# A change to a kernel

A Trainium2 kernel in raw Bass. Each change is traced through the code before it is run; then its result is given, and at the end why.

## The inputs

From the reference program:

~~~python
D_MODEL = 1024
BATCH = 1
SEQ = 512
DEPTH = 2
DEC_BATCH = 8
DEC_SEQ = 8
PAST_LEN = 1024
PAGE_SIZE = 128
N_A_LAYERS = DEPTH // 2
N_B_LAYERS = DEPTH - N_A_LAYERS
D_FF = 2816
CONV_WIDTH = 31
CONV_INNER = D_MODEL
GROUPS = ((128, 1), (512, 4), (2048, 16))
N_GROUPS = 3
HEADS_PER_GROUP = 8
HEAD_DIM = 64
ATTN_WIDTH = HEADS_PER_GROUP * HEAD_DIM
Q_WIDTH = N_GROUPS * ATTN_WIDTH
KV_WIDTH = N_GROUPS * 2 * ATTN_WIDTH
N_BUCKETS = 32
MAX_DISTANCE = 2048
QBLOCK = 128
EPS = 1e-6
NEG_INF = -1e30
kernel_name = "yoco_conformer_dilated_attn_step"
_drawn_inputs = setup_inputs
def setup_inputs(seed: int = 0) -> dict:
    key = jax.random.key(seed)
    ks = jax.random.split(key, 24)
    def nrm(k, shape, scale):
        return jax.random.normal(k, shape, jnp.float32) * scale
    def buf(w):
        return min(w, PAST_LEN)
    kvshape = (2, HEADS_PER_GROUP, HEAD_DIM)
    return {
        "x_prompt": nrm(ks[0], (BATCH, SEQ, D_MODEL), 1.0),
        "x_sample": nrm(ks[1], (DEC_BATCH, DEC_SEQ, D_MODEL), 1.0),
        "state_conv": nrm(ks[2], (N_A_LAYERS, DEC_BATCH, CONV_WIDTH - 1, CONV_INNER), 0.5),
        "cache_kv_w128": nrm(ks[3], (DEC_BATCH, buf(GROUPS[0][0])) + kvshape, 1.0),
        "cache_kv_w512": nrm(ks[4], (DEC_BATCH, buf(GROUPS[1][0])) + kvshape, 1.0),
        "cache_kv_w2048": nrm(ks[5], (DEC_BATCH, buf(GROUPS[2][0])) + kvshape, 1.0),
        "norms": 1.0 + nrm(ks[6], (DEPTH, 3, D_MODEL), 0.02),
        "ffn_w_in": nrm(ks[7], (DEPTH, 2, D_MODEL, 2 * D_FF), D_MODEL ** -0.5),
        "ffn_w_out": nrm(ks[8], (DEPTH, 2, D_FF, D_MODEL), D_FF ** -0.5),
        "conv_w_pw1": nrm(ks[9], (N_A_LAYERS, D_MODEL, 2 * CONV_INNER), D_MODEL ** -0.5),
        "conv_b_pw1": nrm(ks[10], (N_A_LAYERS, 2 * CONV_INNER), 0.02),
        "conv_w_dw": nrm(ks[11], (N_A_LAYERS, CONV_WIDTH, CONV_INNER), CONV_WIDTH ** -0.5),
        "conv_b_dw": nrm(ks[12], (N_A_LAYERS, CONV_INNER), 0.02),
        "conv_ln_g": 1.0 + nrm(ks[13], (N_A_LAYERS, CONV_INNER), 0.02),
        "conv_ln_b": nrm(ks[14], (N_A_LAYERS, CONV_INNER), 0.02),
        "conv_w_pw2": nrm(ks[15], (N_A_LAYERS, CONV_INNER, D_MODEL), CONV_INNER ** -0.5),
        "conv_b_pw2": nrm(ks[16], (N_A_LAYERS, D_MODEL), 0.02),
        "norm_kv": 1.0 + nrm(ks[17], (D_MODEL,), 0.02),
        "w_kv": nrm(ks[18], (D_MODEL, KV_WIDTH), D_MODEL ** -0.5),
        "attn_w_q": nrm(ks[19], (N_B_LAYERS, D_MODEL, Q_WIDTH), D_MODEL ** -0.5),
        "attn_w_o": nrm(ks[20], (N_B_LAYERS, ATTN_WIDTH, D_MODEL), ATTN_WIDTH ** -0.5),
        "rel_bias": nrm(ks[21], (N_BUCKETS, N_GROUPS * HEADS_PER_GROUP), 0.5),
        "norm_final": 1.0 + nrm(ks[22], (D_MODEL,), 0.02),
    }
def setup_inputs(seed=0):
    import zlib
    import numpy as np
    out = dict(_drawn_inputs(seed))
    spreads = {}
    factors = {'conv_ln_g': 4.029,
     'conv_ln_b': 4.637,
     'conv_b_pw2': 2.859,
     'norm_kv': 8.162,
     'norm_final': 8.045}
    for name, (base, spread) in spreads.items():
        noise = np.random.default_rng([zlib.crc32(name.encode()), seed]).standard_normal(out[name].shape)
        drawn = base * np.exp(spread * noise) if base else spread * noise
        out[name] = __import__('jax').numpy.asarray(drawn.astype(out[name].dtype))
    for name, factor in factors.items():
        out[name] = (out[name] * factor).astype(out[name].dtype)
    return out
~~~

## The kernel

This version passes the check below. Parts that the changes do not touch are left out, as marked.

~~~python
import concourse.bass as bass
from concourse import mybir
import numpy as np
f32, f32r = mybir.dt.float32, mybir.dt.float32r
ALU, ACT, AX = mybir.AluOpType, mybir.ActivationFunctionType, mybir.AxisListType
P = 128
D, FF, SEQ, NB, NT = 1024, 2816, 512, 8, 8
SMP = NB * NT
TOK = SEQ + SMP
HALF = TOK // 2
KD, KF = D // P, FF // P
CW = 31
CD = 5
CP = KD - CD
HEADS, HD, AW = 8, 64, 512
PAIRS = HEADS * HD // P
# ... lines 17 to 28 left out
C1, C2, C0, CN = 0, 512, 1024, 1152
SC = CN + 3 * NT
# ... lines 31 to 46 left out
def bias_onehots():
# ... lines 48 to 74 left out
    rows = np.zeros((NT, P), np.float32)
# ... lines 76 to 80 left out
class Steps:
    def __init__(self, engine, sem):
        self.engine, self.sem, self.n, self.i, self.per = engine, sem, 0, None, 0
    def mark(self, instruction):
        instruction.then_inc(self.sem, 1)
        self.n += 1
    def wait(self, back=0):
        at = self.n - back
        self.engine.wait_ge(self.sem, at if self.i is None else self.i * self.per + at)
    def loop(self, i, per):
        self.i, self.per, self.start = i, per, self.n
    def end(self, times):
        assert self.n - self.start == self.per, (self.n - self.start, self.per)
        self.n, self.i = self.start + self.per * times, None
def trunk_program(nc, I, O):
    sb0 = (nc.sbuf_usable_end - nc.sbuf_bytes_remaining + 63) // 64 * 64
    at = [sb0]
    def place(name, shape, dt=f32):
        t = nc.alloc_sbuf_tensor_at(name, shape, dt, offset=at[0])
        at[0] += (int(np.prod(shape[1:])) * 4 + 31) // 32 * 32
        return t
    xT = place("xT", [P, KD, 2, HALF])
    hH = place("hH", [P, KD, 2, HALF], f32r)
    hL = place("hL", [P, KD, 2, HALF], f32r)
    wst = place("wst", [P, 4, SLOT])
    wH = place("wH", [P, 2, SLOT], f32r)
    wL = place("wL", [P, 2, SLOT], f32r)
    rstd = place("rstd", [P, 2, HALF])
    par = place("par", [P, KD, NPAR])
    ident = place("ident", [P, P])
    ones = place("ones", [P, P])
    ta = place("ta", [P, 2, HALF])
    tb = place("tb", [P, 2, HALF])
    eps = place("eps", [P, 1])
    rstdT = place("rstdT", [P, 8])
    void = place("void", [P, 1])
    A0 = at[0]
    def region(*what):
        at[0] = A0
        got = [place(*w) for w in what]
        assert at[0] <= A_END, (what, at[0] - A0)
        return got
    A_END = nc.sbuf_usable_end
    actH, actL = region(("actH", [P, KF, 2, HALF], f32r), ("actL", [P, KF, 2, HALF], f32r))
    xr, parR, relE, relq, E1, E2, Ebad, sel, selm, Rsb, sbias0 = region(
        ("xr", [P, TT, D]), ("parR", [NPAR, D]), ("relE", [33, 24]), ("relq", [P, 24]), ("E1", [33, R_LEN]),
        ("E2", [P, 2, SC]), ("Ebad", [NT, SC]), ("sel", [P, 2, 3, P]), ("selm", [NT, P]), ("Rsb", [24, R_LEN]),
        ("sbias0", [P, SC]))
    UW = 30 + SEQ + NB * (30 + NT)
# ... lines 130 to 133 left out
    c_end = at[0]
    at[0] = A0 + 2 * 384
    tS = place("tS", [P, 2, 4 * SMP])
    diagH, diagL, uH, uL = [], [], [], []
    for slot, base in enumerate((c_end - 2 * KD * TOK * 4, sb0 + KD * TOK * 4)):
        at[0] = base
        diagH.append(place(f"diagH{slot}", [P, CW, P], f32r))
        diagL.append(place(f"diagL{slot}", [P, CW, P], f32r))
        uH.append(place(f"uH{slot}", [P, 30 + SEQ], f32r))
        uL.append(place(f"uL{slot}", [P, 30 + SEQ], f32r))
    kvst, = region(("kvst", [P, 2, TT, AW]))
    qT, oT, kin, vin, bT, qc, kT, sP, pT, oS, stat = region(
# ... lines 146 to 154 stand in the diff
    at[0] = H0
    kTs, sS, ptS, sbias = (place("kTs", [P, PAIRS, SC]), place("sS", [P, SC]), place("ptS", [P, 10, P]),
                           place("sbias", [P, SC]))
    assert at[0] <= H0 + 2 * KD * TOK * 4
    at[0] = H0
    yg, yst = place("yg", [P, KD, 2, HALF]), place("yst", [P, 2, D])
    assert at[0] <= H0 + 2 * KD * TOK * 4
    ps = nc.alloc_psum_tensor("ps", [P, 8, 512], f32)
    def pair(p):
        return ps[:, 2 * p:2 * p + 2, 0:HALF]
    def tile(t, k):
        return t[:, k] if isinstance(k, int) else t[:, bass.ds(k, 1)].rearrange("p o a b -> p (o a) b")
    def tokens(t, k=None):
        return (t[:] if k is None else tile(t, k)).rearrange("p a b -> p (a b)")
    def column(k, row):
        return par[:, k:k + 1, row] if isinstance(k, int) else par[:, bass.ds(k, 1), row]
    rvec = nc.dram_tensor("rvec", (24, R_LEN), f32, kind="Internal").ap()
    sbd = nc.dram_tensor("sbd", (P, SC), f32, kind="Internal").ap()
    kvs = nc.dram_tensor("kvs", (TOK, 6 * AW), f32, kind="Internal").ap()
    kvs3 = kvs.rearrange("t (g x) -> (t g) x", g=3)
    names = """par_in x_in bias_in st_in rvec_out sbd_out sbias_in kv_out0 kv_out1 kv_copy cache_copy state_copy
        conv_out y_out w_h w_ready pe_chunk wo_even evac x_ready h_h h_ready sq_ready ss_done std_ready ssT_done
# ... lines 177 to 183 stand in the diff
    FB = {f"ffn{n}_in": KF * n for n in range(4)}
    HB, hn = {}, 0
    for name, k in (("ffn0_in", 8), ("pw1", 8), ("pw2", 8), ("ffn1_in", 8), ("kv", 8), ("ffn2_in", 8), ("q", 8),
                    ("wo", 4), ("ffn3_in", 8)):
        HB[name] = hn
        hn += k
    XV = dict(ffn0_in=0, pw1=1, ffn1_in=2, kv=3, ffn2_in=3, q=4, ffn3_in=5, final=6)
    GAIN = dict(ffn0_in=NORM, pw1=NORM + 1, ffn1_in=NORM + 2, kv=NORM_KV, ffn2_in=NORM + 3, q=NORM + 4,
                ffn3_in=NORM + 5, final=NORM_F)
    AFTER = dict(ffn0_out="pw1", pw2="ffn1_in", ffn1_out="kv", ffn2_out="q", wo="ffn3_in", ffn3_out="final")
    ROUND = dict(ffn0_in=1, pw1=2, ffn1_in=3, ffn2_in=4, q=5, ffn3_in=6)
    ROUNDT = dict(kv=1, final=2)
# ... lines 196 to 198 left out
    for n in range(4):
        w_view[f"ffn{n}_in"] = I["ffn_w_in"][n // 2, n % 2].rearrange("(k p) n -> p k n", p=P)
        w_view[f"ffn{n}_out"] = I["ffn_w_out"][n // 2, n % 2].rearrange("(k p) n -> p k n", p=P)
    w_view["pw1"] = I["conv_w_pw1"][0].rearrange("(k p) n -> p k n", p=P)
    w_view["pw2"] = I["conv_w_pw2"][0].rearrange("(k p) n -> p k n", p=P)
    w_view["kv"] = I["w_kv"].rearrange("(k p) n -> p k n", p=P)
    w_view["q"] = I["attn_w_q"][0].rearrange("(k p) n -> p k n", p=P)
    w_view["wo"] = I["attn_w_o"][0].rearrange("(k p) n -> p k n", p=P)
    def chunk_source(sp, ph, i, s):
        w = w_view[ph]
        def at_col(x):
            return x if isinstance(x, int) else sp.snap(x)
        if ph.endswith("_in") or ph == "pw1":
            half = FF if ph != "pw1" else D
            return w[:, :, bass.ds(at_col(i * 2 * P + s // 2 * P + s % 2 * half), P)]
        if ph.endswith("_out"):
            return w[:, s % 2 * (KF // 2):(s % 2 + 1) * (KF // 2), bass.ds(at_col(i * 2 * P + s // 2 * P), P)]
        if ph in ("pw2", "q"):
            return w[:, :, bass.ds(at_col(i * 4 * P + s * P), P)]
        if ph == "kv":
            return w[:, 2 * s:2 * s + 2, bass.ds(at_col(i * AW), AW)]
        return w[:, :, bass.ds(at_col(i * 8 * P + s * 2 * P), 2 * P)]
    @block.sync
    def _(sp):
        sp.dma_start(parR[NORM:NORM + 6, :], I["norms"].rearrange("a b n -> (a b) n")).then_inc(S["par_in"], 16)
        sp.dma_start(parR[NORM_KV:NORM_KV + 1, :], I["norm_kv"][None, :]).then_inc(S["par_in"], 16)
        sp.dma_start(parR[NORM_F:NORM_F + 1, :], I["norm_final"][None, :]).then_inc(S["par_in"], 16)
        sp.dma_start(parR[B_PW1:B_PW1 + 2, :], I["conv_b_pw1"].rearrange("a (b n) -> (a b) n", b=2)
                     ).then_inc(S["par_in"], 16)
        for row, name in ((B_DW, "conv_b_dw"), (LN_G, "conv_ln_g"), (LN_B, "conv_ln_b"), (B_PW2, "conv_b_pw2")):
            sp.dma_start(parR[row:row + 1, :], I[name]).then_inc(S["par_in"], 16)
        sp.dma_start(parR[W_DW:NPAR, :], I["conv_w_dw"][0]).then_inc(S["par_in"], 16)
        sp.dma_start(xr[:, 0:4, :], I["x_prompt"][0].rearrange("(k p) n -> p k n", p=P)).then_inc(S["x_in"], 16)
        sp.dma_start(xr[0:SMP, 4, :], I["x_sample"].rearrange("b t n -> (b t) n")).then_inc(S["x_in"], 16)
# ... lines 233 to 240 left out
        sp.dma_start(relE[0:32, :], I["rel_bias"]).then_inc(S["bias_in"], 16)
        for q in range(4):
            sp.dma_start(relq[32 * q:32 * q + 32, :], I["rel_bias"]).then_inc(S["bias_in"], 16)
        sp.dma_start(E1[:], I["onehot"]).then_inc(S["bias_in"], 16)
        sp.dma_start(E2[:], I["onehot_sample"].rearrange("h p c -> p h c")).then_inc(S["bias_in"], 16)
        sp.dma_start(Ebad[:], I["unseen_sample"]).then_inc(S["bias_in"], 16)
        sp.dma_start(selm[:], I["unseen_rows"]).then_inc(S["bias_in"], 16)
# ... lines 248 to 250 left out
        def stream(ph, start=0):
# ... lines 252 to 255 left out
            else:
                with sp.Fori(start, n) as i:
# ... lines 258 to 262 left out
            chunk("pw1", 0, s)
        sp.wait_ge(S["pe_chunk"], CB["pw1"])
        sp.dma_start(stR[:], I["state_conv"][0].rearrange("(h b) t n -> (b t) h n", h=2)).then_inc(S["st_in"], 16)
        stream("pw1", 1)
        for ph in ("pw2", "ffn1_in", "ffn1_out", "kv", "ffn2_in", "ffn2_out", "q", "wo"):
            stream(ph)
        sp.wait_ge(S["rvec_out"], 16)
        sp.wait_ge(S["sbd_out"], 16)
        sp.wait_ge(S["kv_out0"], 16 * 6)
# ... lines 272 to 278 stand in the diff
                for kv, dst, sem in ((0, kin, "k_in"), (1, vin, "v_in")):
                    if kv and j and not g:
                        sp.wait_ge(S["pv_done"], 8 * j)
                    src = kvs[0:SEQ, (2 * g + kv) * AW + j * P:(2 * g + kv) * AW + (j + 1) * P]
                    src = src.rearrange("(k p) n -> p k n", p=P) if g == 0 else src.rearrange("(a r) n -> a r n", r=4)
                    sp.dma_start(dst[:, 4 * g:4 * g + 4, :], src).then_inc(S[sem], 16)
            if j:
                sp.wait_ge(S["s_evac"], 1 + 8 * j)
            for h2 in range(2):
                h = 2 * j + h2
                for g, (off, step, col, n) in enumerate(((0, 4, 0, T0W), (R0_LEN, 1, T0W, P),
                                                         (R0_LEN + R1_LEN, 1, T0W + P, P))):
                    src = bass.AP(rt, (8 * g + h) * R_LEN + off, [[step, P], [1, n]])
                    sp.dma_start(bT[:, h2, col:col + n], src).then_inc(S["b_in"], 16)
# ... lines 293 to 314 stand in the diff
        sp.wait_ge(S["cache_copy"], 16 * 24)
        sp.wait_ge(S["state_copy"], 16)
        sp.wait_ge(S["conv_out"], 16 * 9)
        for t in range(TT):
            sp.wait_ge(S["y_ready"], t + 1)
            if t < 4:
                sp.dma_start(O["y_prompt"][0, t * P:(t + 1) * P, :], yst[:, t % 2, :]).then_inc(S["y_out"], 16)
            else:
                sp.dma_start(O["y_sample"].rearrange("b t n -> (b t) n"), yst[0:SMP, t % 2, :]
# ... lines 324 to 326 left out
    def _(pool):
        me = Steps(pool, S["pool_self"])
        me.mark(nc.gpsimd.memset(ident[:], 0.0))
        me.wait()
        nc.gpsimd.affine_select(out=ident[:], in_=ident[:], compare_op=ALU.not_equal, fill=1.0, base=0,
                                pattern=[[-1, P]], channel_multiplier=1).then_inc(S["ident_ready"], 1)
        def squares(version):
            for k in range(KD):
                pool.wait_ge(S["x_ready"], KD * version + k + 1)
                if k == 0:
                    me.mark(nc.gpsimd.tensor_tensor(tokens(tb), tokens(xT, k), tokens(xT, k), ALU.mult))
                    continue
                me.mark(nc.gpsimd.tensor_tensor(tokens(ta), tokens(xT, k), tokens(xT, k), ALU.mult))
                me.wait()
                add = nc.gpsimd.tensor_tensor(tokens(tb), tokens(tb), tokens(ta), ALU.add)
                if k < KD - 1:
                    me.mark(add)
                    me.wait()
                else:
                    add.then_inc(S["sq_ready"], 1)
        def shift_cache(g, entries=range(NB), ph=None, start=0, every=0):
            for at_, b in enumerate(entries):
                if ph:
                    pool.wait_ge(S["pe_chunk"], CB[ph] + start + at_ * every)
                n = CACHE[g] - NT
                src = I[f"cache_kv_w{WIN[g]}"][b, NT:CACHE[g]].rearrange("t v h d -> t (v h d)")
                dst = O[f"kv{g}_sample"][b, 0:n].rearrange("t v h d -> t (v h d)")
                pool.dma_start(dst, src).then_inc(S["cache_copy"], 16)
# ... lines 355 to 359 left out
        pool.dma_start(O["conv_sample"][0, :, 0:CW - 1 - NT], I["state_conv"][0, :, NT:]).then_inc(S["state_copy"], 16)
        def diag_low(n):
            nc.gpsimd.tensor_tensor(diagL[n % 2][:], ident[:].rearrange("p (o c) -> p o c", o=1).broadcast_to([P, CW, P]),
                                    wdL[:, n, :].rearrange("p (k o) -> p k o", o=1).broadcast_to([P, CW, P]),
                                    ALU.mult).then_inc(S["diag_l"], 1)
# ... lines 365 to 368 left out
        def sample_taps(q):
# ... lines 370 to 383 left out
            for k in range(CW):
                if k < CW - 1:
                    if k:
                        me.wait()
                    product(k + 1)
                if k == 0:
                    me.wait(1)
                    nx = nc.gpsimd.tensor_tensor(
                        c, term(0), par[:, tiles, B_DW:B_DW + 1].broadcast_to([P, 4, SMP]), ALU.add)
                else:
                    me.wait(1 if k < CW - 1 else 0)
# ... lines 395 to 418 left out
        for n in range(6):
            pool.wait_ge(S["kv_evac"], 5 * n + 10)
            cols = slice(n * AW, (n + 1) * AW)
            out = S[f"kv_out{n % 2}"]
            pool.dma_start(kvs[0:SEQ, cols].rearrange("(k p) n -> p k n", p=P), kvst[:, n % 2, 0:4, :]).then_inc(out, 16)
            pool.dma_start(kvs[SEQ:TOK, cols], kvst[0:SMP, n % 2, 4, :]).then_inc(out, 16)
        pool.wait_ge(S["kv_out0"], 16 * 6)
        pool.wait_ge(S["kv_out1"], 16 * 6)
        for g in range(3):
            keep = min(WIN[g], SEQ)
            cols = slice(2 * g * AW, 2 * (g + 1) * AW)
            pool.dma_start(O[f"kv{g}_prompt"][0].rearrange("t v h d -> t (v h d)"), kvs[SEQ - keep:SEQ, cols]
                           ).then_inc(S["kv_copy"], 16)
            pool.dma_start(O[f"kv{g}_sample"][:, CACHE[g] - NT:].rearrange("b t v h d -> b t (v h d)"),
                           kvs[SEQ:TOK, cols].rearrange("(b t) n -> b t n", t=NT)).then_inc(S["kv_copy"], 16)
# ... lines 434 to 438 left out
    def _(act):
        me = Steps(act, S["act_self"])
        def split_high(c, s, size):
# ... lines 442 to 448 left out
            nc.scalar.copy(wH[:, s % 2, 0:size], wst[:, s, 0:size]).then_inc(S["w_h"], 1)
# ... lines 450 to 460 left out
        def std_tokens(ph):
            act.wait_ge(S["ssT_done"], ROUNDT[ph])
            nc.scalar.activation(rstdT[:, 0:4], ps[:, 6, 0:4], ACT.Sqrt, scale=1.0 / D, bias=eps[:, 0:1])
            nc.scalar.activation(rstdT[0:SMP, 4:5], ps[0:SMP, 6, 4:5], ACT.Sqrt, scale=1.0 / D,
                                 bias=eps[0:SMP, 0:1]).then_inc(S["stdT_ready"], 1)
        def ffn_in(ph):
            std(ph)
            n = CHUNKS[ph] // 4
            def body(i, last):
                for u in range(2):
# ... lines 471 to 474 left out
                    nc.scalar.activation(ta[:], ta[:], ACT.Silu).then_inc(S["silu_done"], 1)
                    split_high(i * 4 + (CB[ph] + 2 * u + 3), (2 * u + 3) % 4, size)
                    act.wait_ge(S["act_in"], f + (FB[ph] + 1))
                    nc.scalar.copy(tile(actH, f), tb[:]).then_inc(S["act_h"], 1)
# ... lines 479 to 499 left out
        for n, (a, b) in enumerate(((C1, C2), (C2, C0), (C0, SC))):
            nc.scalar.copy(sbias0[:, a:b], ps[:, 5 + n, 0:b - a]).then_inc(S["b_ev"], 1)
# ... lines 502 to 506 left out
        nc.scalar.copy(wdH[:], par[:, CD:KD, W_DW:NPAR]).then_inc(S["wd_h"], 1)
# ... lines 508 to 511 left out
        def u_high(n):
            act.wait_ge(S["u_ready"], CD + n + 1)
            nc.scalar.copy(uH[n % 2][:], ucat[:, CD + n, 0:30 + SEQ]).then_inc(S["uh_ready"], 1)
        def conv_out(n):
            act.wait_ge(S["conv_mm"], n + 1)
            nc.scalar.activation(tokens(cT, CD + n)[:, 0:SEQ], ps[:, 2 + n, :], ACT.Identity,
                                 bias=par[:, CD + n:CD + n + 1, B_DW]).then_inc(S["cp_ready"], 1)
        high = wdH[:].bitcast(f32)
        for ct in range(KD):
# ... lines 521 to 529 left out
            nc.scalar.activation(tb[:], tb[:], ACT.Sigmoid, bias=column(ct, B_PW1 + 1)).then_inc(S["glu_done"], 1)
# ... lines 531 to 542 left out
        for n in range(4):
            rows = 30 if n < 2 else SMP
# ... lines 545 to 547 left out
        for k in range(KD):
# ... lines 549 to 551 left out
            nc.scalar.activation((ta, tb)[k % 2][:], cT[:, k], ACT.Square).then_inc(S["csq_ready"], 1)
# ... lines 553 to 555 left out
        for k in range(KD):
            act.wait_ge(S["ln_in"], k + 1)
            me.mark(nc.scalar.activation(cT[:, k], cT[:, k], ACT.Silu, scale=par[:, k:k + 1, LN_G],
                                         bias=par[:, k:k + 1, LN_B]))
            me.wait()
            nc.scalar.copy(cH[:, k], cT[:, k]).then_inc(S["h_h"], 1)
# ... lines 562 to 568 left out
        std_tokens("kv")
        with act.Fori(0, 5) as i:
            for s in range(4):
                split_high(i * 4 + (CB["kv"] + 2 + s), (s + 2) % 4, SIZE["kv"])
        for s in range(4):
            split_high(CB["kv"] + 20 + 2 + s, (s + 2) % 4, SIZE["kv"] if s < 2 else NEXT_SIZE["kv"])
# ... lines 575 to 584 left out
        with act.Fori(0, PAIRS) as j:
            act.wait_ge(S["kt_tr"], j + 1)
            nc.scalar.copy(kT[:, 2, :], ps[:, 2, :]).then_inc(S["kt_a"], 1)
            def exp(u):
                act.wait_ge(S["sm_ready"], j * 8 + (u + 1))
                o = u % 2
                nc.scalar.activation(sP[:, o, :], sP[:, o, :], ACT.Exp, bias=stat[:, u:u + 1],
                                     accum_out=stat[:, 8 + u:9 + u]).then_inc(S["p_ready"], 1)
            exp(0)
            exp(1)
            for u in range(8):
                act.wait_ge(S["pt_done"], j * 8 + (u + 1))
                if u >= 2:
                    act.wait_ge(S["pv_done"], j * 8 + (u - 1))
                nc.scalar.copy(pT[:, u % 2, :], ps[:, 4:6, :].rearrange("p a b -> p (a b)")[:, 0:768]
# ... lines 600 to 624 stand in the diff
        for m in range(KD):
            if m % 2 == 0:
                c = m // 2 + 2
                split_high(CB["wo"] + c, c % 4, SIZE["wo"] if c < 4 else NEXT_SIZE["wo"])
            gain_high("ffn3_in", m)
        ffn_in("ffn3_in")
        ffn_out("ffn3_out")
        std_tokens("final")
    @block.vector
    def _(dve):
        me = Steps(dve, S["dve_self"])
# ... lines 636 to 641 left out
        def gain_low(ph, k):
# ... lines 643 to 645 left out
            nc.vector.scalar_tensor_tensor(tile(hL, k), tile(xT, k), column(k, GAIN[ph]), tile(hH, k).bitcast(f32),
                                           ALU.mult, ALU.subtract).then_inc(S["h_ready"], 1)
# ... lines 648 to 651 left out
        def invert_std(ph):
            dve.wait_ge(S["std_ready"], ROUND[ph])
            me.mark(nc.vector.reciprocal(rstd[:], rstd[:]))
            me.wait()
        def ffn_in(ph):
# ... lines 657 to 659 left out
            def body(i, last):
                for u in range(2):
                    f = i * 2 + u
                    size = NEXT_SIZE[ph] if last and u else SIZE[ph]
# ... lines 664 to 671 left out
                    nc.vector.tensor_tensor(tb[:], ta[:], tb[:], ALU.mult).then_inc(S["act_in"], 1)
# ... lines 673 to 722 left out
        me.wait()
        dve.wait_ge(S["bias_in"], 16 * 9)
        for tg in range(2):
            for t4 in range(4):
                t = 4 * tg + t4
                q = slice(32 * t4, 32 * t4 + 32)
                dst = sel[q, tg, :, :].rearrange("p g (j x) -> p g j x", j=PAIRS)[:, :, :, t:t + NT + 1:NT]
# ... lines 730 to 748 left out
        def taps(n):
            for x in range(done[0], min(done[0] + n, CD * CW)):
# ... lines 751 to 755 left out
                else:
                    me.wait()
# ... lines 758 to 766 left out
        for ct in range(KD):
# ... lines 768 to 782 left out
            nc.vector.scalar_tensor_tensor(
                us[:, ct, :, 30:30 + NT], a[:, SEQ:TOK].rearrange("p (b t) -> p b t", b=NB), w,
                g[:, SEQ:TOK].rearrange("p (b t) -> p b t", b=NB), ALU.add, ALU.mult).then_inc(S["u_ready"], 1)
# ... lines 786 to 800 left out
        me.wait()
        dve.wait_ge(S["cc_ready"], KD)
        for k in range(KD):
            nc.vector.tensor_tensor(cT[:, k], cT[:, k], rstd[:], ALU.mult).then_inc(S["ln_in"], 1)
# ... lines 805 to 816 left out
        nc.vector.reciprocal(rstdT[0:SMP, 4:5], rstdT[0:SMP, 4:5]).then_inc(S["kv_evac"], 5)
        me.wait()
        dve.wait_ge(S["kv_evac"], 5)
        for n in range(6):
            for s in range(4):
                c = 4 * n + s + 2
                if s == 3:
                    if n >= 2:
                        dve.wait_ge(S[f"kv_out{n % 2}"], 32 * (n // 2))
                    dve.wait_ge(S["pe_chunk"], CB["kv"] + 4 * n + 4)
                    for t in range(TT):
                        r = P if t < 4 else SMP
                        nc.vector.tensor_scalar(kvst[0:r, n % 2, t, :], ps[0:r, t, :], rstdT[0:r, t:t + 1], None,
                                                ALU.mult).then_inc(S["kv_evac"], 1)
# ... lines 831 to 836 left out
        for c in range(12):
            split_low(CB["q"] + c + 2, (c + 2) % 4, SIZE["q"] if c < 10 else NEXT_SIZE["q"])
            dve.wait_ge(S["pe_chunk"], CB["q"] + c + 1)
            nc.vector.tensor_tensor(qT[:, c, :].rearrange("p (a b) -> p a b", a=2), pair((2 + c) % 4), rstd[:],
                                    ALU.mult).then_inc(S["evac"], 1)
        dve.wait_ge(S["evac"], MB["q"] + 12 + 4)
        nc.vector.memset(void[:], 0.0).then_inc(S["s_evac"], 1)
        qp = qT[:, :, 0:SEQ].rearrange("p (g j) (a r) -> p g j r a", g=3, r=4)
        def bias_max(j, u):
            r, h2, o = u // 2, u % 2, u % 2
# ... lines 847 to 849 left out
            nc.vector.scalar_tensor_tensor(sP[:, o, 0:SEQ], ps[:, 2 * o, :], HD ** -0.5,
                                           bT[:, h2, 3 - r:3 - r + SEQ], ALU.mult, ALU.add)
            nc.vector.scalar_tensor_tensor(sP[:, o, SEQ:768], ps[:, 2 * o + 1, 0:256], HD ** -0.5,
                                           bT[:, h2, T0W:], ALU.mult, ALU.add).then_inc(S["s_evac"], 1)
            dve.wait_ge(S["s_evac"], j * 8 + (u + 2))
            me.mark(nc.vector.reduce_max(stat[:, 16 + u:17 + u], sP[:, o, :], AX.X))
            me.wait()
            nc.vector.tensor_scalar(stat[:, u:u + 1], stat[:, 16 + u:17 + u], -1.0, None, ALU.mult
                                    ).then_inc(S["sm_ready"], 1)
        with dve.Fori(0, PAIRS) as j:
            me.loop(j, 16)
            for g in range(3):
                src = qp[:, g, bass.ds(j, 1)].rearrange("p o r a -> p (o r) a")
# ... lines 863 to 871 left out
            for u in range(8):
# ... lines 873 to 875 left out
                dve.wait_ge(S["pv_done"], j * 8 + (u + 1))
                me.mark(nc.vector.reciprocal(stat[:, 24 + u:25 + u], stat[:, 8 + u:9 + u]))
                me.wait()
                nc.vector.tensor_scalar(oS[:, u // 2, HD * o:HD * (o + 1)], ps[:, 6 + o, 0:HD],
                                        stat[:, 24 + u:25 + u], None, ALU.mult).then_inc(S["o_evac"], 1)
            dve.wait_ge(S["ot_done"], j + 1)
            ot = tokens(oT, j)[:, 0:SEQ].rearrange("p (a r) -> p r a", r=4)
            nc.vector.tensor_copy(ot, ps[:, 4, :].rearrange("p (r a) -> p r a", r=4)[:, :, ::-1]
                                  ).then_inc(S["ot_ready"], 1)
# ... lines 885 to 939 stand in the diff
        for m in range(KD):
            residual("wo", m, CB["wo"] + m // 2, m % 2, 1.0)
            if m % 2 == 1:
                c = m // 2 + 2
                split_low(CB["wo"] + c, c % 4, SIZE["wo"] if c < 4 else NEXT_SIZE["wo"])
            gain_low("ffn3_in", m)
        ffn_in("ffn3_in")
        ffn_out("ffn3_out")
        dve.wait_ge(S["stdT_ready"], 2)
        me.mark(nc.vector.reciprocal(rstdT[:, 0:4], rstdT[:, 0:4]))
        me.mark(nc.vector.reciprocal(rstdT[0:SMP, 4:5], rstdT[0:SMP, 4:5]))
        me.wait()
        me.wait(1)
        for t in range(TT):
# ... lines 954 to 957 left out
            nc.vector.tensor_scalar(yst[0:r, t % 2, :], ps[0:r, 2 * (t % 2):2 * (t % 2) + 2, :].rearrange(
                "p a b -> p (a b)"), rstdT[0:r, t:t + 1], None, ALU.mult).then_inc(S["y_ready"], 1)
    @block.tensor
    def _(pe):
# ... lines 962 to 969 left out
        def square_sum():
            for t in range(2):
                nx = nc.tensor.matmul(ps[:, 2 + t, 0:HALF], ones[:], tb[:, t, :], start=True, stop=True)
            return nx
        def square_sum_tokens():
            t_ = tokens(tb)
# ... lines 976 to 979 left out
        def in_phase(ph, squared=False):
            n, cb, mb = CHUNKS[ph] // 4, CB[ph], MB[ph]
            def body(i, first):
                for s in range(4):
# ... lines 984 to 993 left out
                    if first and s == 0 and not squared:
                        pe.wait_ge(S["sq_ready"], XV[ph] + 1)
# ... lines 996 to 1039 left out
        def sample_bias(out, a, b, g, step=1):
# ... lines 1041 to 1053 left out
        for k in range(KD):
# ... lines 1055 to 1060 left out
            if k == 0:
                pe.wait_ge(S["sq_ready"], XV["pw1"] + 1)
# ... lines 1063 to 1081 left out
        def mean_of(k, last=False):
# ... lines 1083 to 1130 left out
        pe.wait_ge(S["sq_ready"], XV["kv"] + 1)
        square_sum_tokens()
        for k in range(KD):
            pe.wait_ge(S["h_ready"], HB["kv"] + k + 1)
        hHf, hLf = hH[:].rearrange("p k a b -> p k (a b)"), hL[:].rearrange("p k a b -> p k (a b)")
        with pe.Fori(0, 6) as n:
            for s in range(4):
                pe.wait_ge(S["w_ready"], n * 4 + (CB["kv"] + s + 1))
# ... lines 1139 to 1155 left out
        with pe.Fori(0, PAIRS) as j:
            pe.wait_ge(S["k_in"], j * 48 + 48)
            pe.wait_ge(S["s_evac"], j * 8 + 1)
            for x in range(12):
                nx = nc.tensor.transpose(ps[:, x // 4, x % 4 * P:(x % 4 + 1) * P], kin[:, x, :], ident[:])
# ... lines 1161 to 1164 left out
            def scores(u):
                r, h2, o = u // 2, u % 2, u % 2
                q = slice(HD * h2, HD * (h2 + 1))
# ... lines 1168 to 1177 left out
            for u in range(8):
                r, h2, o = u // 2, u % 2, u % 2
                pe.wait_ge(S["p_ready"], j * 8 + (u + 1))
                for x in range(6):
                    nx = nc.tensor.transpose(ps[:, 4 + x // 4, x % 4 * P:(x % 4 + 1) * P],
                                             sP[:, o, x * P:(x + 1) * P], ident[:])
# ... lines 1184 to 1186 left out
                pe.wait_ge(S["pt_ready"], j * 8 + (u + 1))
                if u >= 2:
                    pe.wait_ge(S["o_evac"], j * 8 + (u - 1))
                for x in range(6):
                    v = vin[:, x if x < 4 else 4 * (x - 3) + r, HD * h2:HD * (h2 + 1)]
                    nx = nc.tensor.matmul(ps[:, 6 + o, 0:HD], pT[:, o, x * P:(x + 1) * P], v, start=x == 0,
                                          stop=x == 5)
                nx.then_inc(S["pv_done"], 1)
            pe.wait_ge(S["o_evac"], j * 8 + 8)
# ... lines 1196 to 1257 stand in the diff
            if m >= 2:
                pe.wait_ge(S["x_ready"], KD * XV["ffn3_in"] + m - 1)
            for k in range(PAIRS):
                if m == 0:
                    pe.wait_ge(S["h_ready"], HB["wo"] + k + 1)
                cols = slice(k * 2 * P + m % 2 * P, k * 2 * P + m % 2 * P + P)
                nx = split_mm(halves(m % 2), wH[:, s % 2, cols], wL[:, s % 2, cols], oH[:, k], oL[:, k], k == 0,
                              k == PAIRS - 1)
            nx.then_inc(S["wo_even" if m % 2 == 0 else "pe_chunk"], 1)
        in_phase("ffn3_in")
        out_phase("ffn3_out", "ffn3_in")
        pe.wait_ge(S["sq_ready"], XV["final"] + 1)
# ... lines 1270 to 1273 left out
        for t in range(TT):
# ... lines 1275 to 1277 left out
            for k in range(KD):
                nx = nc.tensor.transpose(ps[0:r, 2 * (t % 2) + k // 4, k % 4 * P:(k % 4 + 1) * P],
                                         ygf[:, k, t * P:t * P + r], ident[:])
            nx.then_inc(S["yt"], 1)
    block_cm.__exit__(None, None, None)
_OUTS = (("y_prompt", (1, SEQ, D)), ("y_sample", (NB, NT, D)), ("conv_prompt", (1, 1, CW - 1, D)),
         ("conv_sample", (1, NB, CW - 1, D)), ("kv0_prompt", (1, 128, 2, HEADS, HD)),
         ("kv0_sample", (NB, 128, 2, HEADS, HD)), ("kv1_prompt", (1, SEQ, 2, HEADS, HD)),
         ("kv1_sample", (NB, 512, 2, HEADS, HD)), ("kv2_prompt", (1, SEQ, 2, HEADS, HD)),
         ("kv2_sample", (NB, PAST, 2, HEADS, HD)))
# ... lines 1288 to 1299 left out
~~~

## The check

Each version is built for the chip and then run in the instruction-level simulator with its race detector on. The run must end, and the outputs must be finite and agree with the reference within bounds. A version can fail by a data race, a semaphore race, a deadlock, NaN or inf, wrong values, a read of memory that it has not written, or a refusal by the build. The simulator fills memory that was never written with NaN and refuses most reads of bytes that still belong to an earlier tile. The race detector takes semaphore waits and drains, with what follows from them, as order. Queue order serves between TensorE's matmuls and transposes, except in the row-tile case below; on another engine it does not order a compute instruction's write after an earlier compute instruction's read, whatever the distance. It also counts as data races, when nothing orders them, two engines on one PSUM bank and 32-partition quadrant, reads included; two matmuls from different row tiles of one tiling mode into one bank and quadrant; and two Pool instructions in which different Q7 cores both read or both write the same 16 partitions, the cores being counted from each operand's start partition. A wait on an engine's compute instruction covers its earlier compute instructions. Most reads of SBUF or PSUM bytes last written under another tensor's name are refused, padding included.

## Change 1, to the kernel above

~~~diff
--- before.py
+++ after.py
@@ -146,9 +146,13 @@
         ("qT", [P, 12, TOK]), ("oT", [P, PAIRS, 2, HALF]), ("kin", [P, 12, P]), ("vin", [P, 12, P]),
         ("bT", [P, 2, T0W + 2 * P]), ("qc", [P, 3, 4, P]), ("kT", [P, 3, SEQ]), ("sP", [P, 2, 768]),
         ("pT", [P, 2, 768]), ("oS", [P, 4, P]), ("stat", [P, 32]))
+    kcA = place("kcA", [P, 9, AW])
+    assert at[0] <= A_END
     at[0] = A0 + (12 * TOK + PAIRS * TOK) * 4
-    kc, vc = place("kc", [P, 9, AW]), place("vc", [P, 9, AW])
-    qs, kn, vn, stS = place("qs", [P, 12, 32]), place("kn", [24, AW]), place("vn", [24, AW]), place("stS", [P, 4])
+    kcB, vc = place("kcB", [P, 9, AW]), place("vc", [P, 9, AW])
+    qs, vn, stS, oSs = place("qs", [P, 12, 32]), place("vn", [24, AW]), place("stS", [P, 4]), place("oSs", [P, P])
+    kc = (kcA, kcB)
+    kn = [t[0:24].rearrange("p a b -> p (a b)")[:, 0:AW] for t in (ta, tb)]
     assert at[0] <= A_END
     oH, oL = region(("oH", [P, PAIRS, 2, HALF], f32r), ("oL", [P, PAIRS, 2, HALF], f32r))
     H0 = sb0 + KD * TOK * 4
@@ -177,7 +181,7 @@
         stdT_ready silu_done act_in act_h act_ready ident_ready consts_ready par_t par_ready x_t b_mm b_ev sel_ready
         glu_done st_t st_ready u_ready u_t u_ev c_ready mu_mm cc_ready csq_ready var_mm lnstd_ready ln_in
         kv_evac wd_h wd_ready diag_h diag_l uh_ready ul_ready ul7_ready conv_mm cp_ready cs_ready un_ready q_ready k_in v_in b_in kt_tr kt_d kt_a qc_ready s_done s_evac sm_ready p_ready pt_done pt_ready
-        pv_done o_evac ot_done ot_ready kc_in vc_in ktr ktd kta ss_mm sm2 p2 pn ptr_d ptr_a ptr_mm pv2 o2
+        pv_done o_evac ot_done ot_ready kc_in vc_in ktr ktd kta ss_mm sm2 p2 os_ready ot2 ptr_d ptr_a ptr_mm pv2 o2
         yg_ready yt y_ready dve_self act_self pool_self""".split()
     S = {n: nc.alloc_semaphore(n) for n in names}
     w_in = [nc.alloc_semaphore(f"w_in{s}") for s in range(4)]
@@ -272,7 +276,21 @@
         sp.wait_ge(S["kv_out1"], 16 * 6)
         sp.wait_ge(S["pe_chunk"], CB["q"])
         rt = rvec.tensor
+        c512 = I["cache_kv_w512"].rearrange("b (k p) v h d -> b p k v (h d)", p=P)
+        c128 = I["cache_kv_w128"].rearrange("b p v h d -> b p v (h d)")
+        c2048 = I["cache_kv_w2048"].rearrange("b (k m t) v h d -> b k m t v (h d)", k=4, t=16)
+        def cache_rows(b, kv):
+            dst, new, sem = ((kc[b % 2], kn[b % 2], "kc_in"), (vc, vn[:], "vc_in"))[kv]
+            sp.dma_start(dst[:, 0:4, :], c512[b, :, :, kv, :]).then_inc(S[sem], 16)
+            for k in range(4):
+                sp.dma_start(dst[:, 4 + k, :], c2048[b, k, :, 0:NT, kv, :]).then_inc(S[sem], 16)
+            sp.dma_start(dst[:, 8, :], c128[b, :, kv, :]).then_inc(S[sem], 16)
+            r0 = (SEQ + NT * b) * 3
+            sp.dma_start(new, kvs3[r0:r0 + 24, kv * AW:(kv + 1) * AW]).then_inc(S[sem], 16)
         for j in range(PAIRS):
+            if j == 2:
+                sp.wait_ge(S["sq_ready"], 5)
+                cache_rows(0, 0)
             if j:
                 sp.wait_ge(S["kt_tr"], j)
             for g in range(3):
@@ -293,22 +311,14 @@
         sp.wait_ge(S["pe_chunk"], CB["wo"])
         sp.dma_start(sbias[:], sbd).then_inc(S["sbias_in"], 16)
         sp.wait_ge(S["ot_ready"], PAIRS)
-        c512 = I["cache_kv_w512"].rearrange("b (k p) v h d -> b p k v (h d)", p=P)
-        c128 = I["cache_kv_w128"].rearrange("b p v h d -> b p v (h d)")
-        c2048 = I["cache_kv_w2048"].rearrange("b (k m t) v h d -> b k m t v (h d)", k=4, t=16)
-        for b in range(NB):
-            for kv, dst, new, sem in ((0, kc, kn, "kc_in"), (1, vc, vn, "vc_in")):
-                if b and kv == 0:
-                    sp.wait_ge(S["ktr"], 12 * b)
-                if b and kv == 1:
-                    sp.wait_ge(S["pv2"], b)
-                sp.dma_start(dst[:, 0:4, :], c512[b, :, :, kv, :]).then_inc(S[sem], 16)
-                for k in range(4):
-                    sp.dma_start(dst[:, 4 + k, :],
-                                 c2048[b, k, :, 0:NT, kv, :]).then_inc(S[sem], 16)
-                sp.dma_start(dst[:, 8, :], c128[b, :, kv, :]).then_inc(S[sem], 16)
-                r0 = (SEQ + NT * b) * 3
-                sp.dma_start(new[:], kvs3[r0:r0 + 24, kv * AW:(kv + 1) * AW]).then_inc(S[sem], 16)
+        cache_rows(1, 0)
+        cache_rows(0, 1)
+        for b in range(1, NB):
+            if b < NB - 1:
+                sp.wait_ge(S["ktr"], 12 * b)
+                cache_rows(b + 1, 0)
+            sp.wait_ge(S["pv2"], b)
+            cache_rows(b, 1)
         stream("ffn3_in")
         stream("ffn3_out")
         sp.wait_ge(S["kv_copy"], 16 * 6)
@@ -600,25 +610,30 @@
                                ).then_inc(S["pt_ready"], 1)
                 if u < 6:
                     exp(u + 2)
-        def kt_copies(b):
-            for g in range(1, 12, 2):
-                act.wait_ge(S["ktr"], b * 12 + (g + 1))
+        def kt_copies(i, u, groups):
+            for g in groups:
+                act.wait_ge(S["ktr"], i * 24 + (12 * u + g + 1))
                 jj, x = divmod(g, 3)
                 a, n = ((C1, 512), (C2, 512), (C0, SC - C0))[x]
                 nc.scalar.copy(kTs[:, jj, a:a + n], ps[:, (3, 4, 5, 7)[g % 4], 0:n]).then_inc(S["kta"], 1)
-        def sample_body(b, last):
-            act.wait_ge(S["sm2"], b + 1)
-            nc.scalar.activation(sS[:], sS[:], ACT.Exp, bias=stS[:, 0:1], accum_out=stS[:, 1:2]).then_inc(S["p2"], 1)
-            if not last:
-                kt_copies(b + 1)
-            for x in range(2):
-                act.wait_ge(S["ptr_mm"], b * 3 + (x + 1))
-                nc.scalar.copy(ptS[:, 4 * x:4 * x + 4, :].rearrange("p a b -> p (a b)"), ps[:, 3 + x, :]
-                               ).then_inc(S["ptr_a"], 1)
-        kt_copies(0)
-        with act.Fori(0, NB - 1) as b:
-            sample_body(b, False)
-        sample_body(NB - 1, True)
+        early, late = (0, 1, 2, 3), (8, 9)
+        def sample_body(i, last):
+            for u in range(2):
+                if not (last and u):
+                    kt_copies(i, u + 1, early)
+                act.wait_ge(S["sm2"], i * 2 + (u + 1))
+                nc.scalar.activation(sS[:], sS[:], ACT.Exp, bias=stS[:, 0:1], accum_out=stS[:, 1:2]
+                                     ).then_inc(S["p2"], 1)
+                if not (last and u):
+                    kt_copies(i, u + 1, late)
+                for x in range(2):
+                    act.wait_ge(S["ptr_mm"], i * 6 + (3 * u + x + 1))
+                    nc.scalar.copy(ptS[:, 4 * x:4 * x + 4, :].rearrange("p a b -> p (a b)"), ps[:, 3 + x, :]
+                                   ).then_inc(S["ptr_a"], 1)
+        kt_copies(0, 0, early + late)
+        with act.Fori(0, NB // 2 - 1) as i:
+            sample_body(i, False)
+        sample_body(NB // 2 - 1, True)
         act.wait_ge(S["o2"], NB)
         for k in range(PAIRS):
             nc.scalar.copy(oH[:, k], oT[:, k]).then_inc(S["h_h"], 1)
@@ -885,55 +900,56 @@
             me.end(PAIRS)
         me.mark(nc.vector.memset(qs[:], 0.0))
         oTf = oT[:].rearrange("p j a b -> p j (a b)")
-        def queries(b):
+        def queries(i, u):
             for h2 in range(2):
                 q = slice(HD * h2, HD * (h2 + 1))
-                col = (SEQ + NT * b) if isinstance(b, int) else b * NT + SEQ
-                nx = nc.vector.tensor_copy(qs[q, :, NT * h2:NT * (h2 + 1)], qT[q, :, bass.ds(col, NT)])
+                nx = nc.vector.tensor_copy(qs[q, :, NT * h2:NT * (h2 + 1)],
+                                           qT[q, :, bass.ds(i * (2 * NT) + (SEQ + NT * u), NT)])
             nx.then_inc(S["q_ready"], 1)
-        def kt_copies(b):
-            for g in range(0, 12, 2):
-                dve.wait_ge(S["ktr"], b * 12 + (g + 1))
+        def kt_copies(i, u):
+            for g in (4, 5, 6, 7, 10, 11):
+                dve.wait_ge(S["ktr"], i * 24 + (12 * u + g + 1))
                 jj, x = divmod(g, 3)
                 a, n = ((C1, 512), (C2, 512), (C0, SC - C0))[x]
                 nc.vector.tensor_copy(kTs[:, jj, a:a + n], ps[:, (3, 4, 5, 7)[g % 4], 0:n]).then_inc(S["ktd"], 1)
-        def sample_body(b, last):
-            dve.wait_ge(S["ss_mm"], b + 1)
-            nc.vector.scalar_tensor_tensor(sS[:, 0:C0], ps[:, 0:2, :].rearrange("p a b -> p (a b)"), HD ** -0.5,
-                                           sbias[:, 0:C0], ALU.mult, ALU.add)
-            me.mark(nc.vector.scalar_tensor_tensor(sS[:, C0:SC], ps[:, 2, 0:SC - C0], HD ** -0.5, sbias[:, C0:SC],
-                                                   ALU.mult, ALU.add))
-            me.wait()
-            me.mark(nc.vector.reduce_max(stS[:, 2:3], sS[:], AX.X))
-            me.wait()
-            nc.vector.tensor_scalar(stS[:, 0:1], stS[:, 2:3], -1.0, None, ALU.mult).then_inc(S["sm2"], 1)
-            if not last:
-                queries(b + 1)
-            dve.wait_ge(S["p2"], b + 1)
-            me.mark(nc.vector.reciprocal(stS[:, 3:4], stS[:, 1:2]))
-            me.wait()
-            nc.vector.tensor_scalar(sS[:], sS[:], stS[:, 3:4], None, ALU.mult).then_inc(S["pn"], 1)
-            if not last:
-                kt_copies(b + 1)
-            dve.wait_ge(S["ptr_mm"], b * 3 + 3)
-            nc.vector.tensor_copy(ptS[:, 8, :], ps[:, 5, 0:P])
-            nc.vector.tensor_copy(ptS[0:24, 9, :], ps[0:24, 5, P:2 * P]).then_inc(S["ptr_d"], 1)
-            dve.wait_ge(S["pv2"], b + 1)
-            for h2 in range(2):
-                q = slice(HD * h2, HD * (h2 + 1))
-                col = (SEQ + NT * b) if isinstance(b, int) else b * NT + SEQ
-                o = oTf[q, :, bass.ds(col, NT)]
-                nx = nc.vector.tensor_copy(o, ps[q, 6, 0:P].rearrange("p (j x) -> p j x", j=PAIRS)[:, :, NT * h2:NT * (h2 + 1)])
-            nx.then_inc(S["o2"], 1)
+        def sample_body(i, last):
+            for u in range(2):
+                dve.wait_ge(S["ss_mm"], i * 2 + (u + 1))
+                nc.vector.scalar_tensor_tensor(sS[:, 0:C0], ps[:, 0:2, :].rearrange("p a b -> p (a b)"), HD ** -0.5,
+                                               sbias[:, 0:C0], ALU.mult, ALU.add)
+                me.mark(nc.vector.scalar_tensor_tensor(sS[:, C0:SC], ps[:, 2, 0:SC - C0], HD ** -0.5, sbias[:, C0:SC],
+                                                       ALU.mult, ALU.add))
+                me.wait()
+                me.mark(nc.vector.reduce_max(stS[:, 2:3], sS[:], AX.X))
+                me.wait()
+                nc.vector.tensor_scalar(stS[:, 0:1], stS[:, 2:3], -1.0, None, ALU.mult).then_inc(S["sm2"], 1)
+                if not (last and u):
+                    queries(i, u + 1)
+                    kt_copies(i, u + 1)
+                dve.wait_ge(S["p2"], i * 2 + (u + 1))
+                me.mark(nc.vector.reciprocal(stS[:, 3:4], stS[:, 1:2]))
+                dve.wait_ge(S["ptr_mm"], i * 6 + (3 * u + 3))
+                nc.vector.tensor_copy(ptS[:, 8, :], ps[:, 5, 0:P])
+                nc.vector.tensor_copy(ptS[0:24, 9, :], ps[0:24, 5, P:2 * P]).then_inc(S["ptr_d"], 1)
+                dve.wait_ge(S["pv2"], i * 2 + (u + 1))
+                me.wait()
+                nc.vector.tensor_scalar(oSs[:], ps[:, 6, 0:P], stS[:, 3:4], None, ALU.mult).then_inc(S["os_ready"], 1)
+                dve.wait_ge(S["ot2"], i * 2 + (u + 1))
+                for h2 in range(2):
+                    q = slice(HD * h2, HD * (h2 + 1))
+                    o = oTf[q, :, bass.ds(i * (2 * NT) + (SEQ + NT * u), NT)]
+                    nx = nc.vector.tensor_copy(o, ps[q, 6, 2 * P:3 * P].rearrange("p (j x) -> p j x", j=PAIRS)[
+                        :, :, NT * h2:NT * (h2 + 1)])
+                nx.then_inc(S["o2"], 1)
         dve.wait_ge(S["sbias_in"], 16)
         me.wait()
-        queries(0)
-        kt_copies(0)
-        with dve.Fori(0, NB - 1) as b:
-            me.loop(b, 3)
-            sample_body(b, False)
-            me.end(NB - 1)
-        sample_body(NB - 1, True)
+        queries(0, 0)
+        kt_copies(0, 0)
+        with dve.Fori(0, NB // 2 - 1) as i:
+            me.loop(i, 6)
+            sample_body(i, False)
+            me.end(NB // 2 - 1)
+        sample_body(NB // 2 - 1, True)
         dve.wait_ge(S["o2"], NB)
         for k in range(PAIRS):
             low_of("wo", oL, oT, oH, k)
@@ -1196,62 +1212,66 @@
             for r in range(4):
                 nx = nc.tensor.transpose(ps[:, 4, r * P:(r + 1) * P], oS[:, r, :], ident[:])
             nx.then_inc(S["ot_done"], 1)
-        def transposes(b):
-            pe.wait_ge(S["kc_in"], b * 112 + 112)
+        def transposes(i, u):
+            o = u % 2
+            pe.wait_ge(S["kc_in"], i * 224 + (112 * u + 112))
             for g in range(12):
                 j, x = divmod(g, 3)
                 bank = (3, 4, 5, 7)[g % 4]
-                if g >= 4:
-                    pe.wait_ge(S["ktd" if g % 2 == 0 else "kta"], b * 6 + (g // 2 - 1))
+                if 4 <= g < 8:
+                    pe.wait_ge(S["kta"], i * 12 + (6 * u + g - 3))
+                elif g >= 8:
+                    pe.wait_ge(S["ktd"], i * 12 + (6 * u + g - 7))
                 cols = slice(j * P, (j + 1) * P)
                 if x < 2:
                     for k in range(4):
-                        nx = nc.tensor.transpose(ps[:, bank, k * P:(k + 1) * P], kc[:, 4 * x + k, cols], ident[:])
+                        nx = nc.tensor.transpose(ps[:, bank, k * P:(k + 1) * P], kc[o][:, 4 * x + k, cols], ident[:])
                 else:
-                    nc.tensor.transpose(ps[:, bank, 0:P], kc[:, 8, cols], ident[:])
-                    nx = nc.tensor.transpose(ps[:, bank, P:P + 24], kn[:, cols], ident[0:24, 0:24])
+                    nc.tensor.transpose(ps[:, bank, 0:P], kc[o][:, 8, cols], ident[:])
+                    nx = nc.tensor.transpose(ps[:, bank, P:P + 24], kn[o][:, cols], ident[0:24, 0:24])
                 nx.then_inc(S["ktr"], 1)
-        def sample_body(b, last):
-            pe.wait_ge(S["q_ready"], b + 1)
-            pe.wait_ge(S["ktd"], b * 6 + 6)
-            pe.wait_ge(S["kta"], b * 6 + 6)
-            for j in range(PAIRS):
-                rows = slice(32 * j, 32 * j + 32)
-                for bank, g, a, n in ((0, 1, C1, 512), (1, 2, C2, 512), (2, 0, C0, P)):
-                    nx = nc.tensor.matmul(ps[rows, bank, 0:n], qs[:, 4 * g + j, :], kTs[:, j, a:a + n],
-                                          start=True, stop=True, tile_position=(0, 32 * j))
-                for g in range(3):
-                    nx = nc.tensor.matmul(ps[rows, 2, P + g:P + 24:3], qs[:, 4 * g + j, :], kTs[:, j, CN + g:SC:3],
-                                          start=True, stop=True, tile_position=(0, 32 * j))
-            nx.then_inc(S["ss_mm"], 1)
-            if not last:
-                transposes(b + 1)
-            pe.wait_ge(S["pn"], b + 1)
-            if not last:
-                pe.wait_ge(S["ktd"], b * 6 + 12)
-                pe.wait_ge(S["kta"], b * 6 + 12)
-            for k in range(10):
-                n = P if k < 9 else 24
-                nx = nc.tensor.transpose(ps[0:n, 3 + k // 4, k % 4 * P:(k % 4 + 1) * P], sS[:, k * P:k * P + n],
-                                         ident[:])
-                if k in (3, 7, 9):
-                    nx.then_inc(S["ptr_mm"], 1)
-            pe.wait_ge(S["vc_in"], b * 112 + 112)
-            pe.wait_ge(S["ptr_a"], b * 2 + 2)
-            pe.wait_ge(S["ptr_d"], b + 1)
-            for j in range(PAIRS):
-                cols = slice(j * P, (j + 1) * P)
+        def sample_body(i, last):
+            for u in range(2):
+                pe.wait_ge(S["q_ready"], i * 2 + (u + 1))
+                pe.wait_ge(S["ktd"], i * 12 + (6 * u + 6))
+                pe.wait_ge(S["kta"], i * 12 + (6 * u + 6))
+                for bank, g, a, b, c, step in (
+                        (0, 1, C1, C2, 0, 1), (1, 2, C2, C0, 0, 1), (2, 0, C0, CN, 0, 1),
+                        (2, 0, CN, SC, P, 3), (2, 1, CN + 1, SC, P + 1, 3), (2, 2, CN + 2, SC, P + 2, 3)):
+                    for j in range(PAIRS):
+                        nx = nc.tensor.matmul(ps[32 * j:32 * j + 32, bank, c:c + b - a:step], qs[:, 4 * g + j, :],
+                                              kTs[:, j, a:b:step], start=True, stop=True, tile_position=(0, 32 * j))
+                nx.then_inc(S["ss_mm"], 1)
+                if not (last and u):
+                    transposes(i, u + 1)
+                pe.wait_ge(S["p2"], i * 2 + (u + 1))
+                if not (last and u):
+                    pe.wait_ge(S["ktd"], i * 12 + (6 * u + 12))
+                    pe.wait_ge(S["kta"], i * 12 + (6 * u + 12))
                 for k in range(10):
-                    a = vc[:, k, cols] if k < 9 else vn[:, cols]
                     n = P if k < 9 else 24
-                    nx = nc.tensor.matmul(ps[:, 6, 32 * j:32 * j + 32], a, ptS[0:n, k, 32 * j:32 * j + 32],
-                                          start=k == 0, stop=k == 9)
-            nx.then_inc(S["pv2"], 1)
+                    nx = nc.tensor.transpose(ps[0:n, 3 + k // 4, k % 4 * P:(k % 4 + 1) * P], sS[:, k * P:k * P + n],
+                                             ident[:])
+                    if k in (3, 7, 9):
+                        nx.then_inc(S["ptr_mm"], 1)
+                pe.wait_ge(S["vc_in"], i * 224 + (112 * u + 112))
+                pe.wait_ge(S["ptr_a"], i * 4 + (2 * u + 2))
+                pe.wait_ge(S["ptr_d"], i * 2 + (u + 1))
+                for k in range(10):
+                    n = P if k < 9 else 24
+                    for j in range(PAIRS):
+                        cols = slice(j * P, (j + 1) * P)
+                        a = vc[:, k, cols] if k < 9 else vn[:, cols]
+                        nx = nc.tensor.matmul(ps[32 * j:32 * j + 32, 6, 0:P], ptS[0:n, k, 32 * j:32 * j + 32], a,
+                                              start=k == 0, stop=k == 9, tile_position=(0, 32 * j))
+                nx.then_inc(S["pv2"], 1)
+                pe.wait_ge(S["os_ready"], i * 2 + (u + 1))
+                nc.tensor.transpose(ps[:, 6, 2 * P:3 * P], oSs[:], ident[:]).then_inc(S["ot2"], 1)
         pe.wait_ge(S["ot_ready"], PAIRS)
-        transposes(0)
-        with pe.Fori(0, NB - 1) as b:
-            sample_body(b, False)
-        sample_body(NB - 1, True)
+        transposes(0, 0)
+        with pe.Fori(0, NB // 2 - 1) as i:
+            sample_body(i, False)
+        sample_body(NB // 2 - 1, True)
         for m in range(KD):
             s = m // 2
             pe.wait_ge(S["w_ready"], CB["wo"] + s + 1)
~~~

### Trace

1. The hunks in order.
   - Layout: kcA [P,9,AW] after stat. At A0+36864: kcB, vc, qs, vn, stS, oSs. kn becomes views of ta and tb, rows 0:24, 512 columns.
   - Names: pn goes; os_ready and ot2 arrive.
   - SP: `cache_rows(b, kv)`. Keys of entry 0 load at j == 2; keys of entry b+1 load one entry ahead; values as before. Semaphores kc_in and vc_in.
   - ACT: key copies split early (0–3) and late (8, 9); loop over pairs of entries.
   - DVE: copies 4–7, 10, 11; normalisation moves from sS to oSs (bank 6).
   - PE: transposes from `kc[o]`; regrouped scores; PV with ptS stationary into quadrants of bank 6; one transpose of oSs to bank 6 columns 2P:3P.

2. Space: is kcA inside the region?
   - Offsets from A0: qT 27648, oT to 36864, kin 43008, vin 49152. T0W is not printed; with T0W near 516, bT ends near 55328, then qc, kT, sP, pT at 6144 each to 79904, oS 81952, stat 82080. kcA ends near 100512.
   - actH and actL alone take 2·22·576·4 = 101376 in the same region, so that sum fits under A_END.
   - The second overlay is kcB to 55296, vc 73728, qs 75264, vn 77312, stS 77344, oSs 77856, below kcA's 82080. The two key buffers are disjoint.

3. Is the early write of kcA and ta at j == 2 safe against earlier users?
   - `sp.wait_ge(S["sq_ready"], 5)` is met by the Pool add closing `squares(4)`, which reads ta. That add follows x_ready for version 4, which follows the ffn2_out residuals and so the PE's reads of actH and actL.
   - PE's square sum reads tb, not ta; kn[1] = tb is loaded only after `ot_ready` reaches PAIRS. Both views are read under the names ta and tb, with all 24×512 elements just written by the DMA. No race here.

4. Key-copy counts for one entry. ACT copies 0,1,2,3,8,9 (six kta); DVE copies 4,5,6,7,10,11 (six ktd).
   - PE's g = 4..7 reuse the banks of 0..3 and wait kta ≥ 6b+1..4. g = 8..11 reuse the banks of 4..7 and wait ktd ≥ 6b+1..4. Each wait names exactly the copy that drained the bank.
   - u = 1 gives group u+1 = 2: 24i+24+g+1, which is entry 2(i+1). The last trip, i = 3, u = 0, fetches entry 7; u = 1 fetches none.

5. Can the engines block each other?
   - PE's g = 4 needs ACT's early copies, which come before ACT's sm2 wait. ACT's late copies need exp, which needs sm2, which DVE marks before its own copies. DVE's copies 10 and 11 need g = 10 and 11, which need ktd 3 and 4, from copies 6 and 7.
   - SP at b = 1 waits ktr ≥ 12, then pv2 ≥ 1; PV of entry 0 needs keys of entry 1 and values of entry 0, both already issued. No cycle.

6. PV and bank 6.
   - `ps[32 * j:32 * j + 32, 6, 0:P]` = ptSᵀ·v puts query row 32j+x on partitions, the row index of sS and of `stS[:, 3:4]`. The transpose gives column 32j+x, as the read `"p (j x) -> p j x"` takes it.
   - Four groups are open at once. The Trainium skill's PSUM page says `first_mm` clears the bank only in the quadrants written; each group has its own quadrant, so none loses its partial sum.
   - DVE reads columns 0:P after pv2, PE transposes after os_ready, DVE reads again after ot2. The next PV waits ptr_d of the next entry, marked after those copies on DVE. Closed.

7. Self-waits on DVE. Marks per entry: second score add, reduce_max, reciprocal = 3, so 6 per trip, matching `me.loop(i, 6)` and `me.end(3)`.
   - `me.wait()` before oSs covers the reciprocal. stS[:, 3:4] is overwritten in the next entry after the ot2 wait, which follows os_ready, so the earlier read is done. sS is rewritten after ss_mm of the next entry, which covers the PE transposes that read it.

8. DMA counts on kc_in. Each `cache_rows` call has 1+4+1+1 = 7 DMAs, 112. PE waits `i * 224 + (112 * u + 112)`: 112, 224, 336, … 896. Totals agree. Question: can a count of 112 be reached without all seven DMAs of entry 0?
   - The removed code had one kc buffer and `sp.wait_ge(S["ktr"], 12 * b)` before loading entry b, so PE had already passed kc_in ≥ 112·b and nothing of the semaphore was in flight.
   - Now entry 0's keys are issued at j == 2 and entry 1's by `cache_rows(1, 0)` after `ot_ready`. Between them SP waits kt_tr, s_evac, ot_ready and others, none of which rests on kc_in; PE's first kc_in wait stands behind its own ot_ready wait.
   - So entry 1's DMAs can be open on kc_in when PE waits for 112: six of entry 0 and one of entry 1 satisfy it.

9. A middle trip has the same shape. SP at b = 1 waits ktr ≥ 12, which implies kc_in ≥ 112 at best, then issues entry 2. Entry 1's seven may still be open, and PE's wait for 224 can be met partly by entry 2. At b = 6, ktr ≥ 72 implies kc_in ≥ 672, while entry 6 (to 784) and entry 7 (to 896) are both open.
   - Does queue order help? The Trainium skill's DMA page says completion is not FIFO per issuing engine, and that two DMAs in flight sharing one semaphore can let a wait pass before the first has landed; it asks for a semaphore per in-flight slot. All these loads share kc_in.
   - The kernel's other streams respect this: kv_out0 and kv_out1 are split by parity, w_in has one semaphore per slot, k_in reloads wait on kt_tr, and vc_in reloads wait on pv2.

10. Score slices. Bank 2: `c:c + b - a:step` from P, P+1, P+2 with lengths 24, 23, 22 at step 3 gives 8 columns each, matching `CN + g:SC:3`. vc, vn and oSs are filled before their reads. Nothing else opens.

11. Forecast. Layout, PSUM hand-offs, marks and deadlock all close. What stays open is kc_in: from its first wait, different DMA increments can satisfy the same threshold, since nothing orders entry 1's increments after PE's wait for entry 0. That follows from program structure on every schedule, whether or not the timing lets stale bytes through. The unordered read of kcA is its consequence, so a data-race report is the second candidate. A semaphore race is expected.

Verdict before the run: it fails with a semaphore race (chance of passing: 8 in 100).

### Result

The version failed with a semaphore race.

~~~text
SemaphoreRace: PE (I-9283) waits for semaphore $182 kc_in >= 112, which can be met by SP (I-639) (incremented it to 112) and also by SP (I-673) (incremented it to 128): on hardware the wait may pass after either.
~~~

## Trying a fix

Step 8 found it: I-639 belongs to entry 0's keys and I-673 to entry 1's, likely their last and first loads. Each key buffer needs its own semaphore, counted per reuse; `vc_in` needs none, since `pv2` already closes each entry before its reload.

~~~diff
--- before.py
+++ after.py
@@ -182,5 +182,5 @@
         glu_done st_t st_ready u_ready u_t u_ev c_ready mu_mm cc_ready csq_ready var_mm lnstd_ready ln_in
         kv_evac wd_h wd_ready diag_h diag_l uh_ready ul_ready ul7_ready conv_mm cp_ready cs_ready un_ready q_ready k_in v_in b_in kt_tr kt_d kt_a qc_ready s_done s_evac sm_ready p_ready pt_done pt_ready
-        pv_done o_evac ot_done ot_ready kc_in vc_in ktr ktd kta ss_mm sm2 p2 os_ready ot2 ptr_d ptr_a ptr_mm pv2 o2
+        pv_done o_evac ot_done ot_ready kc_in0 kc_in1 vc_in ktr ktd kta ss_mm sm2 p2 os_ready ot2 ptr_d ptr_a ptr_mm pv2 o2
         yg_ready yt y_ready dve_self act_self pool_self""".split()
     S = {n: nc.alloc_semaphore(n) for n in names}
@@ -281,5 +281,5 @@
         c2048 = I["cache_kv_w2048"].rearrange("b (k m t) v h d -> b k m t v (h d)", k=4, t=16)
         def cache_rows(b, kv):
-            dst, new, sem = ((kc[b % 2], kn[b % 2], "kc_in"), (vc, vn[:], "vc_in"))[kv]
+            dst, new, sem = ((kc[b % 2], kn[b % 2], f"kc_in{b % 2}"), (vc, vn[:], "vc_in"))[kv]
             sp.dma_start(dst[:, 0:4, :], c512[b, :, :, kv, :]).then_inc(S[sem], 16)
             for k in range(4):
@@ -1215,5 +1215,5 @@
         def transposes(i, u):
             o = u % 2
-            pe.wait_ge(S["kc_in"], i * 224 + (112 * u + 112))
+            pe.wait_ge(S[f"kc_in{o}"], i * 112 + (112 * (u // 2) + 112))
             for g in range(12):
                 j, x = divmod(g, 3)
~~~

Entry 2i+u now waits for its own parity's 112, 224, 336 or 448. SP loads entry b+1 only after `ktr` reaches 12b, which follows PE's wait for entry b-1 on that semaphore, so no foreign increment can fill a count. One semaphore is added and u = 2 needs the next count, which `u // 2` gives. The main risk is a fault hidden in left-out users of `ta` or in the regrouped PSUM writes; the printed order closes those. Chance of passing: 85 in 100.

The patched version passed the check.

The pass confirms that one key semaphore per buffer removes the race and that the counts by parity add up; the patched version was not run on a chip. The try said that the printed order closes the risk in left-out users of `ta`; printed lines cannot show that, and only the pass settles it, in the simulator. The patch cures the fault: each entry's wait now counts only its own buffer's loads. It adds no wait and gives up none of the early loading of keys. `vc_in` needs no mending, because `pv2` comes between its loads.

## Why change 1 failed

The deciding rule is the simulator's: an increment that a wait did not count, but that can fill its count, is safe only when it is ordered after that wait or after the increments that the wait counted, and the second entry's loads were ordered after neither. Before the change, `sp.wait_ge(S["ktr"], 12 * b)` ahead of every reload of the single `kc` supplied that order. A chip could be harmed too: the Trainium skill's DMA page records stale reads on trn2 from this pattern. The failing version was not run on a chip.

The trace in hindsight. The forecast of a semaphore race was right. Step 8 decided it, with "six of entry 0 and one of entry 1 satisfy it". Step 2 rested on an assumed T0W near 516, which is not printed. Step 3's clearance of `ta` and step 9's remark on `w_in` rested on lines partly left out. None of these carries the verdict. The patched version changes only the key semaphores, so its pass also settles in the simulator the doubts of steps 2 to 7 and 10 over space, early writes, copies, deadlock and bank 6. Step 11's second candidate, the unordered read of kcA, has the same cause, and the patched version does not have it.

To carry over. When a change turns one DMA buffer into two and loads the next entry ahead, check that the later load's increments are ordered after the consumer's wait for the earlier load, or after the increments which that wait counts. Where neither holds, give each buffer its own semaphore. Matching totals do not show that the right transfers landed.
